# A change to a kernel

A Trainium2 kernel in raw Bass. Each change is traced through the code before it is run; then its result is given, and at the end why.

## The inputs

From the reference program:

~~~python
D_MODEL = 1024
BATCH = 1
SEQ = 256
DEPTH = 2
DEC_BATCH = 8
DEC_SEQ = 1
PAST_LEN = 2048
PAGE_SIZE = 128
N_BRANCH = 4
BRANCH_W = D_MODEL // N_BRANCH
RWKV_N = 64
RWKV_H = BRANCH_W // RWKV_N
RWKV_W_LORA = 32
RWKV_A_LORA = 32
RWKV_G_LORA = 64
RWKV_COLS = 3 * BRANCH_W + RWKV_W_LORA + RWKV_A_LORA + RWKV_G_LORA
RWKV_GN_EPS = 64e-5
ML_DH = 64
ML_H = BRANCH_W // ML_DH
ML_CONV = 4
GLA_H = 4
GLA_DV = BRANCH_W // GLA_H
GLA_DK = GLA_DV // 2
GLA_LORA = 16
GLA_TAU = 16.0
RG_BLOCKS = 4
RG_BW = BRANCH_W // RG_BLOCKS
RG_CONV = 4
RG_C = 8.0
CHUNK = 64
D_FF = 2816
N_EXPERTS = 8
TOP_K = 2
N_DENSE = (DEPTH + 1) // 2
N_MOE = DEPTH // 2
DN_ALPHA = (2 * DEPTH) ** 0.25
DN_BETA = (8 * DEPTH) ** -0.25
LN_EPS = 1e-5
IN_SIZES = (
    RWKV_COLS,
    2 * BRANCH_W,
    BRANCH_W,
    BRANCH_W,
    ML_H,
    ML_H,
    GLA_H * GLA_DK,
    GLA_H * GLA_DK,
    BRANCH_W,
    BRANCH_W,
    GLA_LORA,
    BRANCH_W,
    BRANCH_W,
    N_BRANCH * D_MODEL,
)
~~~

The reference program's inputs, by name, type and shape:

~~~text
x_prompt: float32 [1, 256, 1024]
x_sample: float32 [8, 1, 1024]
state_rwkv_shift: float32 [2, 8, 896]
state_rwkv_S: float32 [2, 8, 4, 64, 64]
state_mlstm_conv: float32 [2, 8, 3, 512]
state_mlstm_C: float32 [2, 8, 4, 64, 64]
state_mlstm_n: float32 [2, 8, 4, 64]
state_mlstm_m: float32 [2, 8, 4]
state_gla_S: float32 [2, 8, 4, 32, 64]
state_rglru_conv: float32 [2, 8, 3, 256]
state_rglru_h: float32 [2, 8, 256]
w_in: float32 [2, 1024, 7320]
b_in: float32 [2, 7320]
rwkv_mu: float32 [2, 896]
rwkv_w0: float32 [2, 256]
rwkv_w_up: float32 [2, 32, 256]
rwkv_a0: float32 [2, 256]
rwkv_a_up: float32 [2, 32, 256]
rwkv_g_up: float32 [2, 64, 256]
rwkv_k_k: float32 [2, 256]
rwkv_k_a: float32 [2, 256]
rwkv_r_k: float32 [2, 4, 64]
rwkv_ln_w: float32 [2, 256]
rwkv_ln_b: float32 [2, 256]
mlstm_conv_w: float32 [2, 4, 512]
mlstm_conv_b: float32 [2, 512]
mlstm_norm_w: float32 [2, 256]
gla_alpha_up: float32 [2, 16, 128]
gla_alpha_b: float32 [2, 128]
gla_norm_w: float32 [2, 256]
rglru_conv_w: float32 [2, 4, 256]
rglru_conv_b: float32 [2, 256]
rglru_wa: float32 [2, 4, 64, 64]
rglru_ba: float32 [2, 256]
rglru_wx: float32 [2, 4, 64, 64]
rglru_bx: float32 [2, 256]
rglru_lambda: float32 [2, 256]
w_branch: float32 [2, 4, 256, 1024]
w_out: float32 [2, 1024, 1024]
ln1_g: float32 [2, 1024]
ln1_b: float32 [2, 1024]
ffn_wg: float32 [1, 1024, 2816]
ffn_wu: float32 [1, 1024, 2816]
ffn_wd: float32 [1, 2816, 1024]
moe_router: float32 [1, 1024, 8]
moe_router_b: float32 [1, 8]
moe_wg: float32 [1, 8, 1024, 2816]
moe_wu: float32 [1, 8, 1024, 2816]
moe_wd: float32 [1, 8, 2816, 1024]
ln2_g: float32 [2, 1024]
ln2_b: float32 [2, 1024]
~~~

## The kernel

This version passes the check below. Parts that the changes do not touch are left out, as marked.

~~~python
from contextlib import ExitStack
import numpy as np
import concourse.bass as bass
from concourse import mybir
F32 = mybir.dt.float32
F32R = mybir.dt.float32r
I32 = mybir.dt.int32
U32 = mybir.dt.uint32
ALU = mybir.AluOpType
ACT = mybir.ActivationFunctionType
AX_X = mybir.AxisListType.X
P = 128
# ... lines 13 to 18 left out
NE = 8
CH = 64
NC = TP // CH
# ... lines 22 to 33 left out
FC = FF // 256
# ... lines 35 to 49 left out
    at, = (gate for gate, name in TAILS.items() if name == tail)
# ... lines 51 to 67 left out
ACT_FILL = {"u.tile5": 13, "rg.gates": 5, "rg.loga": 16, "rg.gelu_in": 1, "rg.var": 1, "ml.conv": 14, "ml.rows": 3,
# ... lines 69 to 80 left out
PAIR = 6 * FC
# ... lines 82 to 113 left out
    at = 0
# ... lines 115 to 118 left out
        PC[name] = at
        at += n
    return at
NPAR = _cols()
CC = {}
# ... lines 124 to 130 stand in the diff
    return at
NCON = _const_cols()
SCRATCH = -(-CC["bo"] // 8) * 8
def constants():
    c = np.zeros((P, NCON), np.float32)
    i = np.arange(P)
# ... lines 137 to 153 stand in the diff
    put("gy", np.concatenate([1.0 * (2 * j + t // 64 == s // 32) for j in range(2)], 1))
    put("gm", 1.0 * (i[:, None] // 32 == np.arange(256)[None] // 64))
    put("reset", np.tile(1.0 * (np.arange(TP) % CH != 0), (P, 1)))
    put("ones", np.ones((P, TP)))
    put("tri", 1.0 * (s < t))
    put("iota", np.tile(np.arange(P), (P, 1)))
    return c
class Steps:
    def __init__(self, nc, ctx, engine, table):
        self.engine = engine
        self.first, self.count, self.sem, self.fired, self.seen = {}, {}, {}, {}, {}
        for name, n in table:
# ... lines 166 to 169 left out
            self.first[name] = g, self.count[g]
# ... lines 171 to 174 left out
    def step(self, name, i=0):
        if RECORD:
            self.seen[name] = self.seen.get(name, 0) + 1
            return self.scratch, 1
        g, first = self.first[name]
        assert self.fired[g] % self.count[g] == first + i, (self.engine, name, i, self.fired[g], self.count[g], first)
        self.fired[g] += 1
        return self.sem[g], 1
    def at(self, name, l, i=0):
        if RECORD:
            return self.scratch, 1
        g, first = self.first[name]
        return self.sem[g], l * self.count[g] + first + i + 1
RECORD = False
PE_TABLE = (
# ... lines 190 to 194 left out
    ("rw.bonus", 1), ("rd.dsa", 1), ("rd.dy", 1), ("rw.turn", 1), ("rw.bk", 2),
    ("rw.l", 2), ("rw.p2", 2), ("rw.p4", 2), ("rw.p8", 2), ("rw.q", 2),
    ("rw.et", 2), ("rw.e", 6), ("rw.wt", 2), ("rw.z", 4), ("rw.s", 4),
# ... lines 198 to 200 left out
ACT_TABLE = (
# ... lines 202 to 205 left out
    ("rw.wa", 1), ("rw.g", 1), ("rw.ksqrt", 1), ("rw.exp", 1), ("rw.p2", 2),
    ("rw.p4", 2), ("rw.p8", 2), ("rw.et", 2), ("rw.wt", 2), ("n0.sq", 1),
# ... lines 208 to 210 left out
DVE_TABLE = (
    ("u.half", 1), ("lg.in", 1), ("rg.conv", 1), ("rg.loga", 1), ("rg.gelu_in", 1),
    ("rg.var", 1), ("rg.out", 1), ("ml.conv", 1), ("ml.rows", 1), ("ml.qk", 1),
# ... lines 214 to 220 left out
    ("rd.dy", 1), ("rd.dout", 1), ("rw.turned", 1), ("rw.bk", 2), ("rw.l", 2),
# ... lines 222 to 226 left out
def col(ap, n):
    return ap.unsqueeze(2).broadcast_to([ap.shape[0], ap.shape[1], n])
def mid(ap, n):
    return ap.unsqueeze(1).broadcast_to([ap.shape[0], n, ap.shape[1]])
def program(nc, A, O):
    with ExitStack() as ctx:
        where, end = {}, [SBUF_FIRST]
        def sb(name, shape, dt=F32, at=None):
# ... lines 235 to 241 left out
        act_of = Steps(nc, ctx, "act", ACT_TABLE)
# ... lines 243 to 268 left out
        con = sb("con", [P, NCON])
        par = sb("par", [P, NPAR])
        half = sb("half", [P, NPAR])
# ... lines 272 to 313 left out
        mW = ctx.enter_context(nc.psum_tensor("mW", [P, 4, 512], F32))
        WF = mW[:, :, :].rearrange("p a b -> p (a b)")
        def C(name, n=P, rows=P):
            return con[0:rows, CC[name]:CC[name] + n]
        mean_of, mean_of_half = (C(name, 1).broadcast_to([P, P]) for name in ("mean", "mean4"))
        def pc(name, i=0, lo=0, hi=P, src=par):
            return src[lo:hi, PC[name] + i:PC[name] + i + 1]
        def hc(name, i=0, lo=0, hi=P):
            return pc(name, i, lo, hi, half)
        class Area:
            def __init__(self, base, at=0):
                self.base, self.at = base, at
            def __call__(self, *shape, rows=P):
                n = int(np.prod(shape))
                assert self.at + n <= self.base.shape[1], (self.at + n, self.base.shape)
                a = self.base[0:rows, self.at:self.at + n]
                self.at += n
                if len(shape) > 1:
                    k = "abcd"[:len(shape)]
                    a = a.rearrange(f"p ({' '.join(k)}) -> p {' '.join(k)}", **dict(zip(k, shape)))
# ... lines 334 to 341 left out
        m0 = sm(TD, rows=P)[0:4, :]
        n_out = sm(2, 9)
        m_out = sm(9, rows=P)[0:4, :]
# ... lines 345 to 351 left out
        sq8 = SQ8[:, :, :].rearrange("p a b -> p (a b)")
        ar = Area(SCR)
# ... lines 354 to 359 left out
        ar = Area(SCR, 2 * LGN)
# ... lines 361 to 368 left out
        ar = Area(SCR, TAIL_AT + 64 + 1536)
# ... lines 370 to 376 left out
        ar = Area(SCR, 2 * LGN)
# ... lines 378 to 385 left out
        ar = Area(SCR, TAIL_AT + 64)
        GS, GXX = ar(TD, 64), ar(2, TD, 64)
        ar = Area(SCR)
        DL = ar(7, T)
        LW, AA, GG, TH = DL[:, 0:2, :], DL[:, 2:4, :], DL[:, 4:6, :], DL[:, 6, :]
        KKN, K4, RKV, NRM = ar(2, T), ar(2, T), ar(2, T), ar(2, T)
        AR = ar(2, 2, 2, P)
# ... lines 393 to 399 stand in the diff
        SS = ar(2, NC + 1, 64)
        assert ar.at <= 12416, ar.at
        ar = Area(SCR, 7 * T)
# ... lines 403 to 410 stand in the diff
        MOG, GGS = U[:, TMO:TMO + 2, :], U[:, TGG:TGG + 2, :]
        RGY = U[:, TRY:TRY + 2, :]
        GTH = U[:, TRX:TRX + 2, :]
        YW = sq8[:, 0:512].rearrange("p (a b) -> p a b", a=2)
        BRANCH = {RG: RGY, ML: MOG, GL: GGS, RW: U[:, TR:TR + 2, :]}
        HF, FTH = (V8[:, i:i + 4, :].rearrange("p (a b) t -> p a b t", a=2) for i in (0, 4))
        ar = Area(places)
# ... lines 418 to 426 left out
        ar = Area(con, SCRATCH)
# ... lines 428 to 430 left out
        ar = Area(V8[:, :, :].rearrange("p a b -> p (a b)"), 1024)
        HT, ETH = ar(2, 256), ar(2, 256)
        weights, last_user, landings, splits = [], {}, [0] * SLOTS, [0]
        class Weight:
            def __init__(self, source, slot, user, place=None):
# ... lines 436 to 440 left out
                self.raw, self.low = slots[:, slot, :], slots_rounded[:, slot, :]
                if place is not None:
# ... lines 443 to 448 left out
            def hi(self, half):
                return hi_done, 2 * self.split + half + 1
            def lo(self, half):
                return lo_done, 2 * self.split + half + 1
# ... lines 453 to 503 left out
        def _(sp):
            sp.dma_start(X[:, :, :], A["x"]).then_inc(x_in, 16)
            for i, w in enumerate(weights):
# ... lines 507 to 509 left out
                if i == 1:
                    sp.dma_start(con[:, :], A["const"]).then_inc(const_in, 16)
# ... lines 512 to 527 left out
            with sp.Fori(0, tail) as m:
                rows = [((m + ahead) & (NE // 2 - 1)) * PAIR for ahead in range(2)]
# ... lines 530 to 610 left out
        def moe_scalar(act, nact):
            def round_weights(m, j):
                act.wait_ge(*landed(m, j))
                act.wait_ge(*used(m, hi_user_before(j)))
                nact.activation(WH[:, HI_SLOT[j % PAIR], :], expert_slot(j), ACT.Copy).then_inc(weights_hi, 1)
            def keep_rows(n, part):
                act.wait_ge(rows_gathered, 2 * n + (part + 1))
                nact.activation(YE[:, 512 * part:512 * part + 512], mW[:, 3 - part, :], ACT.Copy).then_inc(rows_kept, 1)
            def round_tokens(n, u, part):
                act.wait_ge(gathered, 2 * n + (part + 1))
                nact.activation(XEH[:, u, 4 * part:4 * part + 4, :], mW[:, 3 - part, :].rearrange("p (k n) -> p k n", k=4),
                                ACT.Copy).then_inc(gather_kept, 1)
            for i in range(3):
                n = P if i < 2 else TD
                act.wait_ge(rows_turned, i + 1)
                nact.activation(XTH[0:n, i, :], TURNED[i][0:n, :], ACT.Copy).then_inc(rows_hi, 1)
# ... lines 627 to 636 left out
            nact.activation(YEH[:, :], X[:, 0:4, :].rearrange("p a b -> p (a b)")[:, 0:D], ACT.Copy).then_inc(down_kept, 1)
            def keep_turned(m, u, c, last=False):
# ... lines 639 to 644 left out
                nact.activation(HEH[:, b, :], mA[:, 2 + b, 0:256], ACT.Copy).then_inc(turned_hi, 1)
# ... lines 646 to 657 left out
            def experts(m, last):
                for u in range(2):
# ... lines 660 to 685 left out
                    nact.activation(YEH[:, :], WF[:, 0:1024], ACT.Identity, scale=GSLOT[:, u:u + 1]).then_inc(down_kept, 1)
# ... lines 687 to 693 left out
        def _(act):
            nact = nc.scalar
            linked = [0]
            def link(ins):
                linked[0] += 1
                ins.then_inc(act_link, 1)
                act.wait_ge(act_link, linked[0])
# ... lines 701 to 704 left out
            def round_x(half):
                tiles = slice(4 * half, 4 * half + 4)
                nact.activation(XH[:, tiles, :], X[:, tiles, :], ACT.Copy).then_inc(x_hi, 1)
# ... lines 708 to 710 left out
            for l in range(DEPTH):
# ... lines 712 to 715 left out
                act.wait_ge(*dve_of.at("u.half", l))
                def squares(name, tiles):
                    act.wait_ge(*dve_of.at(f"{name}.centred", l))
                    nact.activation(OT[:, tiles, :], OO[:, tiles, :], ACT.Square).then_inc(*act_of.step(f"{name}.sq"))
# ... lines 720 to 744 left out
                def streamed():
                    u = gate = split = 0
                    for n, item in enumerate(PAIRS):
                        while split < len(PAIRS) - PLAIN and split + PLAIN <= n + HI_AHEAD[split]:
# ... lines 749 to 752 left out
                            for half in range(2):
                                nact.activation(halves_of(w.rounded, half), halves_of(w.raw, half), ACT.Copy).then_inc(hi_done, 1)
# ... lines 755 to 774 left out
                def head_norm(name, tiles):
                    fill(f"{name}.centred")
                    act.wait_ge(*dve_of.at(f"{name}.centred", l))
                    nact.activation(OT[:, tiles, :], OO[:, tiles, :], ACT.Square).then_inc(*act_of.step(f"{name}.sq"))
# ... lines 779 to 808 left out
                fill("ml.rows")
                act.wait_ge(*dve_of.at("ml.rows", l))
# ... lines 811 to 857 left out
                nact.activation(GG, mW[:, 0:2, 0:T], ACT.Copy).then_inc(*act_of.step("rw.g"))
# ... lines 859 to 864 left out
                act.wait_ge(*dve_of.at("mt.dv", l))
                nact.activation(DW, LW[:, :, TP:T], ACT.Exp)
                nact.activation(EXPS[:, 0, :, :], RKV[:, :, 0:TP], ACT.Exp)
                nact.activation(EXPS[:, 1, :, :], RKV[:, :, 0:TP], ACT.Exp, scale=-1.0)
                nact.activation(EXPS[:, 2, :, :], BT, ACT.Exp).then_inc(*act_of.step("rw.exp"))
# ... lines 870 to 887 stand in the diff
                fill("rw.state3")
                act.wait_ge(*dve_of.at("rw.state", l, NC - 1))
                store(O["rS"][l], SS[:, :, NC, :])
                head_norm("n0", slice(0, 2))
                fill("rest")
                def norm(i):
                    nact.activation(lam4[:, 0:1], C("eps", 1), ACT.Sqrt)
# ... lines 895 to 902 left out
                    if l and i:
                        act.wait_ge(*pe_of.at("ln.var", l, i))
                        nact.activation(V8[:, 3, :], mW[:, 1, 0:T], ACT.Sqrt, bias=C("eps", 1)).then_inc(*act_of.step("ln.sqrt", i))
                    else:
# ... lines 907 to 909 left out
                        nact.activation(V8[:, 3, :], V8[:, 3, :], ACT.Sqrt, bias=C("eps", 1)).then_inc(*act_of.step("ln.sqrt", i))
# ... lines 911 to 919 left out
                    if l == 0 and i == 1:
                        for p in range(4):
                            act.wait_ge(*x_ready(l, i, p))
                        for half in range(2):
                            round_x(half)
                def round_ffn(i):
# ... lines 926 to 929 left out
                    nact.activation(w.rounded, w.raw, ACT.Copy).then_inc(hi_done, 2)
# ... lines 931 to 935 left out
                if l == DEPTH - 1:
                    act.wait_ge(*dve_of.at("ms.sum", l, 3))
                    for j in range(AHEAD):
                        act.wait_ge(*landed(0, j))
                        nact.activation(WH[:, HI_SLOT[j], :], expert_slot(j), ACT.Copy).then_inc(weights_hi, 1)
# ... lines 941 to 960 left out
        def moe_vector(dve, v, link, linked):
# ... lines 962 to 1014 left out
            def turned(n, u, bank=mW[:, 2, 0:T]):
                dve.wait_ge(placeT_pe, n + 1)
                v.tensor_reduce(GSLOT[:, u:u + 1], bank, AX_X, MAX)
                v.tensor_scalar(PLT[:, u, :], bank, 0.0, None, ALU.is_gt).then_inc(placeT_ready, 1)
            def add(n, i, bank=mW[:, 2:4, 0:T]):
                dve.wait_ge(scattered, n * KT + (i + 2))
                v.tensor_tensor(SQ8[:, i:i + 2, :], SQ8[:, i:i + 2, :], bank, ADD).then_inc(scatter_added, 1)
# ... lines 1022 to 1118 left out
        def _(dve):
            v = nc.vector
            linked = [0, 0]
            def link(ins):
                linked[0] += 1
                links[0] += 1
                own = linked[0]
                ins.then_inc(dve_link, 1)
                between[0](f"link{links[0]}")
                dve.wait_ge(dve_link, own)
            def done(ins, name, i=0):
                ins.then_inc(*dve_of.step(name, i))
                dve.wait_ge(*dve_of.at(name, layer[0], i))
# ... lines 1132 to 1148 left out
                v.tensor_copy(out[:, :, 0:2, 1:9], buf[:, :, 1:3, :])
                return v.tensor_copy(out[:, :, 2, 1:9], src[:, :, TP:T])
            def over_v(x):
                return x.unsqueeze(3).broadcast_to([P, x.shape[1], TD, 64])
            def unit():
# ... lines 1154 to 1159 stand in the diff
                linked[1] += 1
                ins.then_inc(tail_link, 1)
                return linked[1]
            def tail_of(name):
                l = layer[0]
# ... lines 1165 to 1193 left out
                if name == "ml.dnum rest":
# ... lines 1195 to 1199 left out
                    yield from named(v.tensor_tensor(OO[:, 2:4, TP:T], MDT[:, :, 2 * TD:3 * TD], den, MUL), "mt.out")
                if name == "ml.mean":
                    dve.wait_ge(*pe_of.at("n1.mean", l))
                    yield from named(v.tensor_tensor(OO[:, 2:4, :], OO[:, 2:4, :], pair_of(name, l)[:, :, 0:T], SUB), "n1.centred")
                n, tiles = ("n1", slice(2, 4)) if name[0:2] == "ml" else ("n2", slice(4, 6))
# ... lines 1205 to 1207 left out
                if name in ("ml.var rest", "gl.var rest"):
                    dve.wait_ge(*act_of.at(f"{n}.sqrt", l))
                    yield from linked_up(v.reciprocal(OT[:, tiles, :], OT[:, tiles, :]))
                    yield from linked_up(v.tensor_tensor(OO[:, tiles, :], OO[:, tiles, :], OT[:, tiles, :], MUL))
# ... lines 1212 to 1217 left out
                    tail_step(v.scalar_tensor_tensor(gate[:, 0, :], OO[:, tiles.start, :], pc(w, 0), gate[:, 0, :], MUL, MUL))
                    yield
                    yield from named(v.scalar_tensor_tensor(gate[:, 1, :], OO[:, tiles.start + 1, :], pc(w, 1), gate[:, 1, :],
# ... lines 1221 to 1263 left out
            def streamed():
                l, up, n, behind = layer[0], 0, 0, []
                for item in STREAM:
# ... lines 1267 to 1269 left out
                    if item[0] != "up":
# ... lines 1271 to 1273 left out
                        if n < len(PAIRS) and n >= PLAIN:
                            w = of_pair[l, n]
                            for half in range(2):
                                dve.wait_ge(*w.hi(half))
                                v.tensor_tensor(halves_of(w.low, half), halves_of(w.raw, half),
                                                halves_of(w.rounded, half).bitcast(F32), SUB).then_inc(lo_done, 1)
# ... lines 1280 to 1319 left out
            for l in range(DEPTH):
# ... lines 1321 to 1387 left out
                def row(k, lo=0, hi=TP):
                    return MR[0:4, k * T + lo:k * T + hi]
                v.tensor_tensor_scan(row(0), C("ones", TP, 4), f[:, 0:TP], 0.0, MUL, ADD)
                v.tensor_tensor_scan(row(1), f[:, 0:TP], ip[:, 0:TP], 0.0, ADD, MAX)
                link(v.tensor_tensor(row(5, 0, TD), f[:, TP:T], m0, ADD))
                link(v.tensor_tensor(row(1, TP, T), row(5, 0, TD), ip[:, TP:T], MAX))
                v.tensor_tensor(row(5, 0, TD), row(5, 0, TD), row(1, TP, T), SUB)
                v.tensor_tensor(row(5, TD, 2 * TD), ip[:, TP:T], row(1, TP, T), SUB)
                v.tensor_tensor(row(2), ip[:, 0:TP], row(0), SUB)
                v.tensor_tensor(row(3), row(0), row(1), SUB)
                done(v.tensor_copy(m_out, row(1, TP - 1, T)), "ml.rows")
# ... lines 1399 to 1406 left out
                done(v.tensor_copy(row(5, 2 * TD, 3 * TD), row(4, TP, T)), "ml.dec_rows")
# ... lines 1408 to 1426 left out
                done(v.tensor_tensor(OO[:, 2:4, 0:TP], mW[:, 0:2, 0:TP], MDEN[:, :, 0:TP], MUL), "ml.h")
# ... lines 1428 to 1434 left out
                def at_chunk(x, t):
                    return chunks4(x)[:, :, t:t + 1].broadcast_to([P, NC, CH])
                link(v.tensor_scalar(la, la, 1.0 / 16, None, MUL))
                link(v.tensor_tensor_scan(GB, C("reset", TP), la[:, 0:TP], 0.0, MUL, ADD))
# ... lines 1439 to 1456 left out
                v.tensor_copy(GVT, mW[:, 0, :].rearrange("p (a b) -> p a b", a=2))
                done(v.tensor_copy(GKT, mW[:, 1, 0:256].rearrange("p (a b) -> p a b", a=2)), "gl.turned")
                fill("gl.attn")
                dve.wait_ge(*pe_of.at("gl.attn", l))
# ... lines 1461 to 1467 stand in the diff
                v.memset(GSS[:, 0, :], 0.0)
                for e in range(2):
                    ins = v.tensor_tensor(GKV[:, e::2, :], mW[:, e, :].rearrange("p (c n) -> p c n", c=2), mid(C("gm", 256), 2), MUL)
                link(ins)
# ... lines 1472 to 1479 left out
                done(v.tensor_copy(OO[:, 4:6, 0:TP], mW[:, 2:4, 0:TP]), "gl.y")
# ... lines 1481 to 1519 left out
                for j in range(2):
                    ins = v.tensor_tensor_scan(RKV[:, j, 0:TP], C("reset", TP), LW[:, j, 0:TP], 0.0, MUL, ADD)
                link(ins)
                done(v.tensor_tensor(BT, RKV[:, :, 0:TP], LW[:, :, 0:TP], SUB), "rw.cum")
# ... lines 1524 to 1531 left out
                v.tensor_tensor(AR[:, :, :, 0, :], halves(KKN), halves(e_ex), MUL)
                v.tensor_tensor(AR[:, :, :, 1, :], halves(rr), halves(e_in), MUL)
# ... lines 1534 to 1536 left out
                link(v.tensor_tensor(BT, NRM[:, :, 0:TP], e_neg, MUL))
                for j in range(2):
                    plast = PLAST[:, j, :].unsqueeze(2).broadcast_to([P, NC, CH])
                    v.scalar_tensor_tensor(chunks4(B2[:, j, :]), chunks4(BT[:, j, :]), -1.0, plast, MUL, MUL)
# ... lines 1541 to 1546 left out
                for i, dst in enumerate((ATK, BTK, KTK, VTK)):
                    v.tensor_copy(dst, mW[:, i, :].rearrange("p (a b) -> p a b", a=2))
                done(v.memset(SS[:, :, 0, :], 0.0), "rw.turned")
                for g in range(2):
                    fill(f"rw.bk{g}")
# ... lines 1552 to 1570 stand in the diff
                        done(v.tensor_tensor(QT, QT, b2, ADD), f"rw.q{k}", g)
                    b1 = mW[:, 1, :].rearrange("p (a n) -> p a n", a=2)
                    b3 = mW[:, 3, :].rearrange("p (a n) -> p a n", a=2)
                    fill(f"rw.et{g}")
                    dve.wait_ge(*pe_of.at("rw.et", l, g))
# ... lines 1576 to 1580 left out
                    for c in (2 * g, 2 * g + 1):
# ... lines 1582 to 1584 left out
                        done(v.tensor_tensor(ZZ[q0:q0 + 64, g, :].rearrange("p (j e d) -> p e j d", e=2, j=2),
# ... lines 1586 to 1588 left out
                        fill(f"rw.s{c}")
                        dve.wait_ge(*pe_of.at("rw.s", l, c))
                        for j in range(2):
                            ins = v.scalar_tensor_tensor(SS[:, j, c + 1, :], SS[:, j, c, :], PLAST[:, j, c:c + 1],
                                                         mW[:, 0, 64 * j:64 * j + 64], MUL, ADD)
# ... lines 1594 to 1601 stand in the diff
                link(ins)
                link(v.tensor_tensor(OO[:, 0:2, :], OO[:, 0:2, :], kx, ADD))
                done(v.tensor_tensor(rr, OO[:, 0:2, :], GG, MUL), "rw.branch")
                fill("rest")
                def split_ffn(i):
                    w = of_ffn[i]
                    dve.wait_ge(*w.hi(1))
                    v.tensor_tensor(w.low, w.raw, w.rounded.bitcast(F32), SUB).then_inc(lo_done, 2)
                def finish(n, i, kind, name):
                    halves = [slice(0, 4), slice(4, 8)]
                    if i == 4:
                        dve.wait_ge(*pe_of.at("ln.mean", l, n))
                        v.tensor_tensor(SQ8[:, halves[0], :], SQ8[:, halves[0], :], mid(mW[:, 0, 0:T], 4), SUB)\
                            .then_inc(*dve_of.step("ln.centred", n))
                        done(v.scalar_tensor_tensor(SQ8[:, halves[1], :], X[:, halves[1], :], 2 * ALPHA, mid(mW[:, 0, 0:T], 4),
# ... lines 1617 to 1653 left out
                def norm(i):
                    pairs = [slice(2 * p, 2 * p + 2) for p in range(4)]
                    def centre(p):
                        return v.tensor_tensor(SQ8[:, pairs[p], :], SQ8[:, pairs[p], :], mid(shift_bank(l, i), 2), SUB)
                    def scale(p):
                        v.tensor_tensor(SQ8[:, pairs[p], :], SQ8[:, pairs[p], :], mid(V8[:, 3, :], 2), MUL)\
                            .then_inc(*dve_of.step("ln.scaled", 4 * i + p))
                    def shape(p):
# ... lines 1662 to 1730 left out
        def moe_tensor(pe, mm):
# ... lines 1732 to 1741 left out
                    ins = nc.tensor.transpose(mA[0:n, 2, NE * i:NE * i + NE], LT[0:NE, P * i:P * i + n], C("ident", NE, NE))
# ... lines 1743 to 1748 left out
                    ins = nc.tensor.transpose(TURNED[i][0:n, P * k:P * k + P], X[:, k, P * i:P * i + n], C("ident"))
# ... lines 1750 to 1766 left out
                    ins = nc.tensor.transpose(bank[:, P * i:P * i + m], PG[0:m, i, :], C("ident", m, m))
# ... lines 1768 to 1783 left out
                    ins = nc.tensor.transpose(mW[:, 3 - part, P * k:P * k + P], YE[:, f:f + P], C("ident"))
# ... lines 1785 to 1801 left out
                    ins = nc.tensor.transpose(mA[:, 2 + b, P * q:P * q + P], HT[:, b, P * q:P * q + P], C("ident"))
                ins.then_inc(hidden_turned, 1)
            def down(m, u, c, last):
                n, j, b2 = 2 * m + u, pos((0, u, c, 2), last), (FC * u + c) % 2
# ... lines 1806 to 1882 left out
        def _(pe):
            def mm(out, w, x, start=True, stop=True):
                return nc.tensor.matmul(out, w, x, start=start, stop=stop, skip_group_check=True)
            def turn(out, x, n=P):
                return nc.tensor.transpose(out, x, C("ident", n, n))
# ... lines 1888 to 1919 left out
            bo = C("bo")
            pe.wait_ge(x_in, 16)
            for l in range(DEPTH):
# ... lines 1923 to 1928 left out
                def tail_of(name):
# ... lines 1930 to 1941 left out
                    if name == "ml.dnum":
# ... lines 1943 to 1945 left out
                        mm(den[:, 8:16], bo, MDT[:, 1, TD:2 * TD]).then_inc(*pe_of.step("mt.dnum"))
                        yield
                    if name in ("ml.mean", "ml.var", "gl.var"):
                        first = 2 if name[0:2] == "ml" else 4
# ... lines 1950 to 1952 left out
                        else:
                            pe.wait_ge(*act_of.at("n1.sq" if first == 2 else "n2.sq", l))
# ... lines 1955 to 2049 left out
                pe.wait_ge(*dve_of.at("ml.rows", l))
# ... lines 2051 to 2055 left out
                def spread(bank, at, width, x):
                    for h in range(4):
                        j, p0 = h // 2, 64 * (h % 2)
# ... lines 2059 to 2066 left out
                for j in range(2):
                    for b in range(2):
# ... lines 2069 to 2076 left out
                        mm(mW[:, b, 256:384], C("ident"), C("neg"), False, True).then_inc(*pe_of.step("ml.logd", h))
# ... lines 2078 to 2080 left out
                    for at, s, t in ((0, slice(0, P), slice(0, TP)), (256, slice(P, TP), slice(P, TP))):
                        for b in range(2):
                            rows = slice(64 * b, 64 * b + 64)
# ... lines 2084 to 2088 left out
                for j in range(2):
                    for b, lhs in ((j, None), (2 + j, C("ones", 64))):
                        for c in range(2):
                            for e in range(2):
                                h, p0 = 2 * j + e, 64 * e
# ... lines 2094 to 2102 left out
                for j in range(2):
                    for c in range(2):
                        for e in range(2):
                            h, p0 = 2 * j + e, 64 * e
                            mm(mW[p0:p0 + 64, 0, P * j:P * j + 64], MKT[:, c, 64 * h:64 * h + 64],
                               MVT[:, c, 64 * h:64 * h + 64], c == 0, c == 1)
                    for c in range(2):
                        for e in range(2):
                            h, p0 = 2 * j + e, 64 * e
                            ins = mm(mW[p0:p0 + 64, 0, P * j + 64:P * j + 65], MKT[:, c, 64 * h:64 * h + 64], C("ones", 1),
# ... lines 2113 to 2140 left out
                for j in range(2):
                    for c2 in range(2):
                        for h in (2 * j, 2 * j + 1):
                            p0 = 64 * (h % 2)
                            mm(mW[p0:p0 + 64, 2 + j, P * c2:P * c2 + P], GVT[:, c2, 64 * h:64 * h + 64],
# ... lines 2146 to 2163 left out
                for j in range(2):
                    ins = mm(mW[:, 2 + j, 0:T], bo, NRM[:, j, :])
# ... lines 2166 to 2169 left out
                for j in range(2):
                    ins = mm(mW[:, j, 0:T], bo, RKV[:, j, :])
# ... lines 2172 to 2174 left out
                for c in range(2):
                    for j in range(2):
                        o = slice(256 * c + P * j, 256 * c + P * j + P)
                        turn(mW[:, 0, o], AR[:, j, c, 0, :])
                        turn(mW[:, 1, o], B2[:, j, P * c:P * c + P])
                        turn(mW[:, 2, o], K2[:, j, P * c:P * c + P])
                        ins = turn(mW[:, 3, o], U[:, TV + j, P * c:P * c + P])
# ... lines 2182 to 2187 stand in the diff
                    if g:
# ... lines 2189 to 2220 stand in the diff
                    fill(f"rw.p2{g}")
                    pe.wait_ge(*act_of.at("rw.p2", l, g))
                    four(0, P2T, P2)
                    four(1, P2, P2T)
                    four(2, P2, QT).then_inc(*pe_of.step("rw.p4", g))
                    fill(f"rw.p4{g}")
                    pe.wait_ge(*act_of.at("rw.p4", l, g))
                    pe.wait_ge(*dve_of.at("rw.q0", l, g))
                    four(0, P4T, P4)
                    four(2, P4, QT).then_inc(*pe_of.step("rw.p8", g))
                    fill(f"rw.p8{g}")
                    pe.wait_ge(*act_of.at("rw.p8", l, g))
                    pe.wait_ge(*dve_of.at("rw.q1", l, g))
                    four(2, P2, QT).then_inc(*pe_of.step("rw.q", g))
                    fill(f"rw.q2{g}")
                    pe.wait_ge(*dve_of.at("rw.q2", l, g))
                    four(0, NO, QT)
                    apply(1, QT, VW).then_inc(*pe_of.step("rw.et", g))
                    fill(f"rw.et{g}")
                    pe.wait_ge(*act_of.at("rw.et", l, g))
                    pe.wait_ge(*dve_of.at("rw.v0", l, g))
                    for k in range(3):
                        apply((3, 1, 3)[k], ET, YW if k else VW).then_inc(*pe_of.step("rw.e", 3 * g + k))
# ... lines 2244 to 2250 left out
                    for c in (2 * g, 2 * g + 1):
# ... lines 2252 to 2255 left out
                        for n in range(4):
                            e, j = divmod(n, 2)
                            ins = mm(mW[q0:q0 + 64, 1 + 2 * e, 64 * j:64 * j + 64], WT[64 * e:64 * e + 64, j, q0:q0 + 64],
                                     SS[64 * e:64 * e + 64, j, c, :])
# ... lines 2260 to 2262 left out
                        for h in range(4):
                            j, e = divmod(h, 2)
                            out = mW[64 * e:64 * e + 64, 0, 64 * j:64 * j + 64]
                            mm(out, KTK[q0:q0 + 64, g, 64 * h:64 * h + 64], VTK[q0:q0 + 64, g, 64 * h:64 * h + 64], True, False)
                            ins = mm(out, BTK[q0:q0 + 64, g, 64 * h:64 * h + 64],
                                     ZZ[q0:q0 + 64, g, 64 * h:64 * h + 64], False, True)
# ... lines 2269 to 2283 stand in the diff
                pe.wait_ge(*dve_of.at("rd.dout", l))
                head_norm("n0", (0, 1))
                fill("rest")
                pe.wait_ge(*dve_of.at("ms.sum", l, 3))
                for p in range(4):
# ... lines 2289 to 2313 left out
                if l == 0:
                    for p in range(4):
                        pe.wait_ge(x_lo, p + 3)
                        for part in range(2):
                            pe.wait_ge(*of_ffn[part].lo(1))
                            wh, wl = (w.rearrange("p (k n) -> p k n", k=KT) for w in (of_ffn[part].rounded, of_ffn[part].low))
                            for q in range(2):
                                for k in (2 * p, 2 * p + 1):
                                    for w, x in ((wh, XH), (wh, XL), (wl, XH)):
                                        ins = mm(ff_acc(0, 2 * part + q), w[:, k, P * q:P * q + P], x[:, k, :],
                                                 k == 0 and w is wh and x is XH, k == KT - 1 and w is wl)
# ... lines 2325 to 2327 left out
                    for c in range(1, FC):
                        if c >= 2:
                            pe.wait_ge(*dve_of.at("ff.hid", l, c - 2))
                        for part in range(2):
                            i = 2 * c + part
                            pe.wait_ge(*of_ffn[i].lo(1))
                            wh, wl = (w.rearrange("p (k n) -> p k n", k=KT) for w in (of_ffn[i].rounded, of_ffn[i].low))
                            for q in range(2):
                                for k in range(KT):
                                    for w, x in ((wh, XH), (wh, XL), (wl, XH)):
                                        ins = mm(ff_acc(c, 2 * part + q), w[:, k, P * q:P * q + P], x[:, k, :],
                                                 k == 0 and w is wh and x is XH, k == KT - 1 and w is wl)
                            ins.then_inc(*pe_of.step("ff.part", i))
                    pe.wait_ge(*dve_of.at("ff.hid", l, FC - 2))
                    for p in range(4):
                        for w in range(3):
# ... lines 2344 to 2347 left out
                            wh, wl = (x.rearrange("p (k n) -> p k n", k=KT) for x in (of_ffn[i].rounded, of_ffn[i].low))
                            for q in range(2):
                                if w == 0:
                                    free(numbers["d", l, 2 * p + q])
                                for k in tiles:
                                    for a, x in ((wh, HH), (wh, HL), (wl, HH)):
                                        ins = mm(acc("d", l, 2 * p + q), a[:, k % KT, P * q:P * q + P], x[:, k, :],
                                                 k == 0 and a is wh and x is HH, k == FT - 1 and a is wl)
# ... lines 2356 to 2367 left out
    rw, mqk, mv, mo, mi, mf, gq, gk, gv, gg, ga, rx, ry, gates = off[:14]
    cols = -np.ones((NM, P), np.int64)
    r = np.arange(P)
    for first, n, tile in ((rw, 7, 0), (mqk, 4, TMQ), (mv, 2, TMV), (mo, 2, TMO), (gq, 1, TGQ), (gk, 1, TGK),
                           (gv, 2, TGV), (gg, 2, TGG), (rx, 2, TRX), (ry, 2, TRY)):
# ... lines 2373 to 2469 left out
    return tuple(np.ascontiguousarray(a) for a in out)
# ... lines 2471 to 2480 left out
~~~

## The check

Each version is built for the chip and then run in the instruction-level simulator with its race detector on. The run must end, and the outputs must be finite and agree with the reference within bounds. A version can fail by a data race, a semaphore race, a deadlock, NaN or inf, wrong values, a read of memory that it has not written, or a refusal by the build. The simulator fills memory that was never written with NaN and refuses most reads of bytes that still belong to an earlier tile.

## Change 1, to the kernel above

~~~diff
--- before.py
+++ after.py
@@ -124,7 +124,7 @@
 def _const_cols():
     at = 0
     for name, n in (("ident", P), ("mean", 1), ("mean4", 1), ("ones", TP), ("tri", P), ("iota", P), ("eps", 1),
-                    ("bo", P), ("bom", P), ("mb", 256), ("mk", 256), ("ml16", P), ("mlo", P),
+                    ("bo", P), ("bom", P), ("mb", P), ("mk", P), ("ml16", 64), ("mlo", 64), ("upto", P),
                     ("i64", 64), ("neg", P), ("gv", 256), ("gy", 256), ("gm", 256), ("reset", TP)):
         CC[name] = at
         at += n
@@ -137,17 +137,20 @@
     s, t = i[:, None], i[None, :]
     def put(name, m):
         c[:m.shape[0], CC[name]:CC[name] + m.shape[1]] = m
-    b64, b16 = s // 64 == t // 64, s // 16 == t // 16
+    b64 = s // 64 == t // 64
     put("ident", np.eye(P))
     put("bo", b64 * 1.0)
     put("bom", b64 / 64.0)
     put("eps", np.full((P, 1), 4 * LN_EPS))
     put("mean", np.full((P, 1), 1.0 / D))
     put("mean4", np.full((P, 1), 2.0 / D))
-    put("mb", np.concatenate([-1.0 * (b16 & (s < t)), -1.0 * (b64 & (s <= t))], 1))
-    put("mk", np.concatenate([1.0 * (b64 & (s < t)), 1.0 * (b64 & (s <= t))], 1))
-    put("ml16", -1.0 * (b16 & (t < s)))
-    put("mlo", -1.0 * (b64 & ~b16 & (t < s)))
+    row, at = s % 64, np.arange(64)[None, :]
+    near = row // 16 == at // 16
+    put("mb", np.concatenate([-1.0 * (near & (row < at)), -1.0 * (row <= at)], 1))
+    put("mk", np.concatenate([1.0 * (row < at), 1.0 * (row <= at)], 1))
+    put("ml16", -1.0 * (near & (at < row)))
+    put("mlo", -1.0 * (~near & (at < row)))
+    put("upto", 1.0 * (b64 & (s <= t)))
     put("i64", 1.0 * (i[:, None] % 64 == np.arange(64)[None]))
     put("neg", np.where(s <= t, 0.0, -1e30))
     put("gv", np.concatenate([1.0 * (2 * j + s // 64 == t // 32) for j in range(2)], 1))
@@ -393,7 +396,7 @@
         BT, KTL, B2, K2 = ar(2, TP), ar(2, TP), ar(2, TP), ar(2, TP)
         DW, DKA, DKN, DK4 = ar(2, TD), ar(2, TD), ar(2, TD), ar(2, TD)
         ATK, BTK, KTK, VTK = ar(2, 256), ar(2, 256), ar(2, 256), ar(2, 256)
-        NB, MKS = ar(4, 256), ar(4, 256)
+        NB, MKS = ar(4, P), ar(4, P)
         VW = BIG[:, TRX * T:TRX * T + 512].rearrange("p (a b) -> p a b", a=2)
         WT = ar(2, P)
         ZZ = BIG[:, TGV * T:TGV * T + 512].rearrange("p (a b) -> p a b", a=2)
@@ -403,8 +406,8 @@
         DS, DX = ar(2, TD, 64), ar(2, TD, 64)
         DY = Area(SCR)(2, TD, 64)
         dead = BIG[:, TMQ * T:TMO * T]
-        ND, NO, P2, P2T = (dead[:, 512 * i:512 * i + 512].rearrange("p (a b) -> p a b", a=4) for i in range(4))
-        P4, P4T, QT, ET = (sq8[:, 512 * i:512 * i + 512].rearrange("p (a b) -> p a b", a=4) for i in range(4))
+        ND, NO, P2, P2T = (dead[:, 256 * i:256 * i + 256].rearrange("p (a b) -> p a b", a=4) for i in range(4))
+        P4, P4T, QT, ET = (sq8[:, 512 + 256 * i:512 + 256 * i + 256].rearrange("p (a b) -> p a b", a=4) for i in range(4))
         EXPS = dead[:, 0:3 * 512].rearrange("p (a b t) -> p a b t", a=3, t=TP)
         OO = V8[:, 0:6, :]
         OT = SQ8[:, 0:6, :]
@@ -870,18 +873,18 @@
                 for g in range(2):
                     fill(f"rw.p2{g}")
                     act.wait_ge(*pe_of.at("rw.p2", l, g))
-                    nact.activation(P2, mW[:, 0, :], ACT.Copy)
-                    nact.activation(P2T, mW[:, 1, :], ACT.Copy).then_inc(*act_of.step("rw.p2", g))
+                    nact.activation(P2, mW[:, 0, 0:256], ACT.Copy)
+                    nact.activation(P2T, mW[:, 1, 0:256], ACT.Copy).then_inc(*act_of.step("rw.p2", g))
                     fill(f"rw.p4{g}")
                     act.wait_ge(*pe_of.at("rw.p4", l, g))
-                    nact.activation(P4, mW[:, 0, :], ACT.Copy)
-                    nact.activation(P4T, mW[:, 1, :], ACT.Copy).then_inc(*act_of.step("rw.p4", g))
+                    nact.activation(P4, mW[:, 0, 0:256], ACT.Copy)
+                    nact.activation(P4T, mW[:, 1, 0:256], ACT.Copy).then_inc(*act_of.step("rw.p4", g))
                     fill(f"rw.p8{g}")
                     act.wait_ge(*pe_of.at("rw.p8", l, g))
-                    nact.activation(P2, mW[:, 0, :], ACT.Copy).then_inc(*act_of.step("rw.p8", g))
+                    nact.activation(P2, mW[:, 0, 0:256], ACT.Copy).then_inc(*act_of.step("rw.p8", g))
                     fill(f"rw.et{g}")
                     act.wait_ge(*pe_of.at("rw.et", l, g))
-                    nact.activation(ET, mW[:, 0, :], ACT.Copy).then_inc(*act_of.step("rw.et", g))
+                    nact.activation(ET, mW[:, 0, 0:256], ACT.Copy).then_inc(*act_of.step("rw.et", g))
                     fill(f"rw.wt{g}")
                     act.wait_ge(*pe_of.at("rw.wt", l, g))
                     nact.activation(WT, mW[:, 2, 0:256], ACT.Copy).then_inc(*act_of.step("rw.wt", g))
@@ -1154,6 +1157,10 @@
                 return C("i64", 64).unsqueeze(1).unsqueeze(1).broadcast_to([P, 2, TD, 64])
             def two(kind, l, i=0):
                 return pair_of(kind, l, i).rearrange("p j (b v) -> p j b v", b=TD)
+            def by_head(x):
+                return x.rearrange("p (e j) t -> p e j t", e=2)
+            def all_heads(mask):
+                return mask.unsqueeze(1).unsqueeze(1).broadcast_to([P, 2, 2, mask.shape[1]])
             def over_gv(x):
                 return x.unsqueeze(2).broadcast_to([P, TD, 64])
             def tail_step(ins):
@@ -1461,7 +1468,7 @@
                 for c2 in range(2):
                     ins = v.tensor_tensor(GAT[:, c2, :].rearrange("p (h t) -> p h t", h=4),
                                           mW[:, :, P * c2:P * c2 + P],
-                                          mid(con[:, CC["mk"] + P:CC["mk"] + 2 * P], 4), MUL)
+                                          mid(C("upto"), 4), MUL)
                 done(ins, "gl.attn")
                 fill("gl.kv")
                 dve.wait_ge(*pe_of.at("gl.kv", l))
@@ -1552,19 +1559,18 @@
                     dve.wait_ge(*pe_of.at("rw.bk", l, g))
                     if g:
                         dve.wait_ge(*pe_of.at("rw.y", l, 0))
-                    v.tensor_tensor(NB, WF[:, 0:1024].rearrange("p (h t) -> p h t", h=4), mid(C("mb", 256), 4), MUL)
-                    done(v.tensor_tensor(MKS, WF[:, 1024:2048].rearrange("p (h t) -> p h t", h=4), mid(C("mk", 256), 4), MUL),
-                         "rw.bk", g)
+                    v.tensor_tensor(by_head(NB), mW[:, 0:2, 0:256].rearrange("p e (j t) -> p e j t", j=2), all_heads(C("mb")), MUL)
+                    done(v.tensor_tensor(by_head(MKS), mW[:, 2:4, 0:256].rearrange("p e (j t) -> p e j t", j=2),
+                                         all_heads(C("mk")), MUL), "rw.bk", g)
                     fill(f"rw.l{g}")
                     dve.wait_ge(*pe_of.at("rw.l", l, g))
-                    for e in range(2):
-                        m2 = mW[:, e, 0:256].rearrange("p (h t) -> p h t", h=2)
-                        v.tensor_tensor(ND[:, 2 * e:2 * e + 2, :], m2, mid(C("ml16"), 2), MUL)
-                        v.tensor_tensor(NO[:, 2 * e:2 * e + 2, :], m2, mid(C("mlo"), 2), MUL)
-                    v.tensor_tensor(QT, NB[:, :, 0:P], mid(C("ident"), 4), ADD)
+                    low = mW[:, 0:2, 0:P].rearrange("p e (j t) -> p e j t", j=2)
+                    v.tensor_tensor(by_head(ND), low, all_heads(C("ml16", 64)), MUL)
+                    v.tensor_tensor(by_head(NO), low, all_heads(C("mlo", 64)), MUL)
+                    v.tensor_tensor(QT, NB[:, :, 0:64], mid(C("i64", 64), 4), ADD)
                     v.tensor_copy(VW[:, 0, :], ATK[:, g, :])
                     done(v.tensor_copy(VW[:, 1, :], mW[:, 2, 0:256]), "rw.l", g)
-                    b2 = mW[:, 2, :].rearrange("p (h t) -> p h t", h=4)
+                    b2 = mW[:, 2, 0:256].rearrange("p (h t) -> p h t", h=4)
                     for k in range(3):
                         fill(f"{('rw.p4', 'rw.p8', 'rw.q')[k]}{g}")
                         dve.wait_ge(*pe_of.at(("rw.p4", "rw.p8", "rw.q")[k], l, g))
@@ -1594,8 +1600,8 @@
                         done(ins, "rw.state", c)
                     fill(f"rw.y{g}")
                     dve.wait_ge(*pe_of.at("rw.y", l, g))
-                    done(v.tensor_copy(OO[:, 0:2, P * g:P * g + P], mW[:, 2, 0:256].rearrange("p (j t) -> p j t", j=2)),
-                         "rw.y", g)
+                    done(v.tensor_copy(OO[:, 0:2, P * g:P * g + P].rearrange("p j (c t) -> p c j t", c=2),
+                                       mW[:, 2:4, 0:P].rearrange("p c (j t) -> p c j t", j=2)), "rw.y", g)
                 head_norm(fill, "n0", slice(0, 2), 64e-5)
                 for j in range(2):
                     ins = v.tensor_scalar(OO[:, j, :], OO[:, j, :], pc("lnw", j), pc("lnb", j), MUL, ADD)
@@ -2182,6 +2188,9 @@
                 ins.then_inc(*pe_of.step("rw.turn"))
                 fill("rw.turned")
                 pe.wait_ge(*dve_of.at("rw.turned", l))
+                TILES = (0, 0), (1, 1), (0, 1), (1, 0)
+                def half(i):
+                    return slice(64 * i, 64 * i + 64)
                 for g in range(2):
                     tok = slice(P * g, P * g + P)
                     fill(f"rw.again{g}")
@@ -2189,32 +2198,34 @@
                         pe.wait_ge(*dve_of.at("rw.y", l, 0))
                     for j in range(2):
                         for first, w in ((0, BT), (2, KTL)):
-                            for e in range(2):
-                                rows = slice(64 * e, 64 * e + 64)
-                                ins = mm(mW[:, first + e, 256 * j:256 * j + 256], w[rows, j, tok],
-                                         AR[rows, j, g, :, :].rearrange("p a t -> p (a t)"))
+                            for c, e in TILES:
+                                ins = mm(mW[half(c), first + e, P * j:P * j + P].rearrange("p (a t) -> p a t", a=2),
+                                         w[half(e), j, tok][:, half(c)], AR[half(e), j, g, :, half(c)])
                     ins.then_inc(*pe_of.step("rw.bk", g))
                     fill(f"rw.bk{g}")
                     pe.wait_ge(*dve_of.at("rw.bk", l, g))
                     for j in range(2):
-                        for e in range(2):
-                            mm(mW[:, e, P * j:P * j + P], AR[64 * e:64 * e + 64, j, g, 0, :], BT[64 * e:64 * e + 64, j, tok])
+                        for c, e in TILES:
+                            mm(mW[half(c), e, 64 * j:64 * j + 64], AR[half(e), j, g, 0, half(c)], BT[half(e), j, tok][:, half(c)])
                     for n in range(4):
                         e, j = divmod(n, 2)
                         h = 2 * j + e
-                        ins = mm(mW[:, 2, 64 * h:64 * h + 64], MKS[:, n, 0:P], VTK[:, g, 64 * h:64 * h + 64])
+                        for c in range(2):
+                            ins = mm(mW[half(c), 2, 64 * h:64 * h + 64], MKS[half(c), n, 0:64], VTK[half(c), g, 64 * h:64 * h + 64])
                     ins.then_inc(*pe_of.step("rw.l", g))
                     fill(f"rw.l{g}")
                     pe.wait_ge(*dve_of.at("rw.l", l, g))
                     def four(bank, w, x):
                         for n in range(4):
-                            ins = mm(mW[:, bank, P * n:P * n + P], w[:, n, 0:P], x[:, n, 0:P])
+                            for c in range(2):
+                                ins = mm(mW[half(c), bank, 64 * n:64 * n + 64], w[half(c), n, 0:64], x[half(c), n, 0:64])
                         return ins
                     def apply(bank, w, x):
                         for n in range(4):
                             h = 2 * (n % 2) + n // 2
                             o = mW[:, bank, :].rearrange("p (a n) -> p a n", a=2)[:, :, 64 * h:64 * h + 64]
-                            ins = mm(o, w[:, n, 0:P], x[:, :, 64 * h:64 * h + 64])
+                            for c in range(2):
+                                ins = mm(o[half(c)], w[half(c), n, 0:64], x[half(c), :, 64 * h:64 * h + 64])
                         return ins
                     four(0, NB, ND)
                     four(1, ND, NB).then_inc(*pe_of.step("rw.p2", g))
@@ -2269,15 +2280,13 @@
                         ins.then_inc(*pe_of.step("rw.s", c))
                     for j in range(2):
                         for w, x in ((VTK, MKS), (ZZ, NB)):
-                            for e in range(2):
-                                h, n, p0 = 2 * j + e, 2 * e + j, 64 * e
-                                mm(mW[p0:p0 + 64, 2, P * j:P * j + P], w[:, g, 64 * h:64 * h + 64], x[:, n, P:2 * P],
-                                   w is VTK, False)
-                        for c in (0, 1):
-                            for e in range(2):
-                                p0 = 64 * e
-                                ins = mm(mW[p0:p0 + 64, 2, P * j + 64 * c:P * j + 64 * c + 64], SS[p0:p0 + 64, j, 2 * g + c, :],
-                                         AR[p0:p0 + 64, j, g, 1, 64 * c:64 * c + 64], False, c == 1)
+                            for c, e in TILES:
+                                h, n = 2 * j + e, 2 * e + j
+                                mm(mW[half(e), 2 + c, 64 * j:64 * j + 64], w[half(c), g, 64 * h:64 * h + 64],
+                                   x[half(c), n, 64:P], w is VTK, False)
+                        for c, e in TILES:
+                            ins = mm(mW[half(e), 2 + c, 64 * j:64 * j + 64], SS[half(e), j, 2 * g + c, :],
+                                     AR[half(e), j, g, 1, half(c)], False, True)
                     ins.then_inc(*pe_of.step("rw.y", g))
                 fill("rw.y1")
                 pe.wait_ge(*dve_of.at("rw.y", l, 1))
~~~

### Trace

1. The hunks, in order:
- `_const_cols`: `mb`, `mk` 256→128, `ml16`, `mlo` 128→64, new `upto` (128).
- `constants`: masks rebuilt on `row = s % 64`.
- `NB`, `MKS` become [P,4,128].
- `ND, NO, P2, P2T` become [P,4,64] in `dead[0:1024]`; `P4, P4T, QT, ET` sit in `sq8[512:1536]`.
- ScalarE copies read columns 0:256.
- Helpers `by_head`, `all_heads`.
- `gl.attn` mask becomes `upto`.
- VectorE `rw.bk`, `rw.l`, `b2` take new views.
- VectorE `rw.y` reads banks 2 and 3.
- PE `TILES`, `half`; `rw.bk`, `rw.l`, `four`, `apply` become 64×64 matmuls.
- PE `rw.y` writes bank `2 + c`.
No semaphore step is added or removed.

2. Constants. The five columns total 512 against 768, so `NCON` falls by 256 and `SCRATCH` stays. `Area(con, SCRATCH)` has 256 fewer columns; its contents are in lines left out. `upto` is `b64 & (s <= t)`, the old second half of `mk`, so `gl.attn` is unchanged. Each `put` width equals its new column width.

3. SBUF aliasing. `NB` and `MKS` shrink by 1024 in total, so `assert ar.at <= 12416` holds more easily. `P2` now lies on `EXPS[:, 1]` (512:1024). ScalarE writes it after PE `rw.p2`, which follows VectorE `rw.l`, which follows the VectorE reads of the exponentials made before `rw.turned`. The new `sq8` views lie inside the old 0:2048, are disjoint from each other and from `YW` (0:512). Each is written under its own name before use: `QT` in `rw.l`, `P4`/`P4T` in `rw.p4`, `ET` in `rw.et`.

4. `rw.bk`. For j=0, first=0, (c,e)=(0,0): bank 0, partitions 0–63, columns 0:128, rows 0–63. (1,1): bank 1, partitions 64–127, rows 64–127. (0,1): bank 1, partitions 0–63, rows 64–127. (1,0): bank 0, partitions 64–127, rows 0–63. Bank `first + e` always receives row tile e. With j=1 (columns 128:256), all of `mW[:, 0:4, 0:256]` is written before VectorE reads it. Slot n = 2e+j agrees with `by_head`. The layout (a t) matches the two 64-column halves of `mb` and `mk`.

5. `rw.l`, `four`, `apply`. The first group writes bank e from row tile e, columns 64j, which covers `low = mW[:, 0:2, 0:P]`. The `MKS`/`VTK` group, `four` and `apply` pair row tile c with output partitions `half(c)`. The two row tiles share a bank but write partitions 0–63 and 64–127, so different quadrants. Each is a single start-and-stop matmul, so cleared written-bits harm nothing. Columns 0:256 are fully written for n=0..3, which is what ScalarE and `b2` read. `i64` is the per-chunk identity that `QT` needs.

6. `rw.y` values. Output `mW[half(e), 2 + c, 64j:64j+64]` sums `VTK`ᵀ`MKS[..., 64:P]`, `ZZ`ᵀ`NB[..., 64:P]` and `SS[.., 2g + c]`ᵀ`AR`. `start` is set only for `w is VTK`, once per (bank, half) and j. The j=1 start clears bits only after the j=0 group has ended. The copy maps `p c (j t)` to `p j (c t)`, so the arithmetic is right.

7. Bank 3 as a new target. Its last printed writer is `rw.z` with e=1, read by VectorE into `ZZ`. The `rw.s` matmuls read `ZZ`; their wait is in lines left out, unchanged. The later overwrite by `rw.bk` g=1 is held by `pe.wait_ge(*dve_of.at("rw.y", l, 0))`, and the end by the wait on `rw.y` 1.

8. Row tiles in `rw.y`. Does one bank × quadrant receive two row tiles with nothing between them? For j=0, as (row tile, bank, partitions):
- `VTK` and then `ZZ`, operands `w[half(c), ...]`: (0,2,0–63), (1,3,64–127), (0,2,64–127), (1,3,0–63).
- `SS`, operands `SS[half(e), ...]`: (0,2,0–63), (1,3,64–127), (1,2,64–127), (0,3,0–63).
For (c,e)=(0,1), bank 2, partitions 64–127, columns 0:64 is written by row tile 0 and four instructions later accumulated by row tile 1. For (1,0), bank 3, partitions 0–63 gets row tile 1 and then row tile 0. At j=1 the `VTK` matmul (0,1) writes bank 2, partitions 64–127 from row tile 0, four instructions after the row-tile-1 write. All are 64×64 tiles of one tiling mode. The only increment is `ins.then_inc(*pe_of.step("rw.y", g))` after both j trips, and the block contains no wait.

9. What the rule says. The Trainium skill, "PSUM — Partial Sum Buffer", states that different row tiles may not access one bank at the same time, that software must synchronise them, and that two such writes of one tiling mode into one bank × quadrant raised the collision error. The Trainium skill, "TensorE: Matmul & The Clock Gate", states that matmuls start and end in program order but that different row tiles overlap, a few nanoseconds apart. Program order therefore does not separate the pair. The intervening matmul (1,1) occupies the same array tile as the `SS` (0,1) matmul and may delay it in practice, but that is timing, not a semaphore.

10. The old block for comparison. Its `VTK`/`ZZ` matmuls used all 128 rows, a different tiling, and its `SS` matmuls kept row tile e on partitions `64e`. No quadrant saw two 64-row tiles. The printed `rw.z` loop sends row tile e to bank `1 + 2 * e`, which also keeps them apart. The mixed-row accumulation is new with this change.

11. Legality. The matmul outputs start at partition 0 or 64, both operands start on the same partition, and N ≤ 128. Each VectorE op has at most one PSUM input and at most three free dimensions, the form that `unit()` already builds. No operand rule is broken.

12. Weighing. Shapes, masks and written-bits close on printed lines, and so do the cross-engine waits apart from those in lines left out, such as the one of `rw.s`. The shrunken `con` scratch cannot be totalled. The open fault is in `rw.y`: writes from row tiles 0 and 1 into the same bank and quadrants (bank 2, partitions 64–127; bank 3, partitions 0–63) with no synchronisation, issued on every schedule from layer 0, g=0. A pass remains possible if the intervening same-tile matmul counts as ordering. The forecast is a PSUM bank conflict reported as a data race.

Verdict before the run: it fails with a data race (chance of passing: 40 in 100).

### Result

The version failed with a data race.

~~~text
PsumBankConflict: PSUM bank conflict (core 0): PE WRITE(mW) and the earlier PE WRITE(mW) both use PSUM bank 6, partitions 64-95, and nothing orders them: the earlier instruction is PE instruction #1455 and engine PE is only synchronized with PE instructions through #1439. PSUM collision: two Tensor Engine matmuls from different row tiles (stationary operands at SBUF partitions 0 and 64, tiling mode 64x64) write the same PSUM bank quadrant (partitions 64-127 and 64-127) without ordering. The PE array runs different row tiles of one tiling mode concurrently; on trn2 this is NRT error 1004 (PSUM_COLLISION) at 4 or more fp32 columns per matmul and silently wrong sums at 1-2 columns.
Prior Instruction I-8620 :  PE Matmult out=[dt.float32@mW_set+132096:[[2048, 64], [1, 64]]] in=[dt.float32@SCR_64_set+9464:[[12416, 64], [1, 64]], dt.float32@BIG_63_set+4816:[[11088, 64], [1, 64]]] start_tensor_calc=False stop_tensor_calc=False tile_size=(64, 64) tile_position=(0, 64) 
Current Instruction I-8624 :  PE Matmult out=[dt.float32@mW_set+132096:[[2048, 64], [1, 64]]] in=[dt.float32@SCR_64_set+798712:[[12416, 64], [1, 64]], dt.float32@SCR_64_set+805048:[[12416, 64], [1, 64]]] start_tensor_calc=False stop_tensor_calc=True tile_size=(64, 64) tile_position=(64, 64) 
~~~

## Trying a fix

Step 8 found it. Prior I-8620 is the `ZZ` matmul (0,1) at tile position (0, 64); current I-8624 is the `SS` matmul (0,1) at (64, 64). Both write `mW` bank 2, named bank 6; #1455 lies beyond #1439.

~~~diff
--- before.py
+++ after.py
@@ -1602,5 +1602,5 @@
                     dve.wait_ge(*pe_of.at("rw.y", l, g))
                     done(v.tensor_copy(OO[:, 0:2, P * g:P * g + P].rearrange("p j (c t) -> p c j t", c=2),
-                                       mW[:, 2:4, 0:P].rearrange("p c (j t) -> p c j t", j=2)), "rw.y", g)
+                                       mW[:, 2:4, P:2 * P].rearrange("p c (j t) -> p c j t", j=2)), "rw.y", g)
                 head_norm(fill, "n0", slice(0, 2), 64e-5)
                 for j in range(2):
@@ -2269,4 +2269,8 @@
                             ins = mm(mW[q0:q0 + 64, 1 + 2 * e, 64 * j:64 * j + 64], WT[64 * e:64 * e + 64, j, q0:q0 + 64],
                                      SS[64 * e:64 * e + 64, j, c, :])
+                        for j in range(2):
+                            for e in range(2):
+                                ins = mm(mW[half(e), 2 + c % 2, P + 64 * j:P + 64 * j + 64], SS[half(e), j, c, :],
+                                         AR[half(e), j, g, 1, half(c % 2)], j == 0, False)
                         ins.then_inc(*pe_of.step("rw.z", c))
                         fill(f"rw.s{c}")
@@ -2283,9 +2287,6 @@
                             for c, e in TILES:
                                 h, n = 2 * j + e, 2 * e + j
-                                mm(mW[half(e), 2 + c, 64 * j:64 * j + 64], w[half(c), g, 64 * h:64 * h + 64],
-                                   x[half(c), n, 64:P], w is VTK, False)
-                        for c, e in TILES:
-                            ins = mm(mW[half(e), 2 + c, 64 * j:64 * j + 64], SS[half(e), j, 2 * g + c, :],
-                                     AR[half(e), j, g, 1, half(c)], False, True)
+                                ins = mm(mW[half(e), 2 + c, P + 64 * j:P + 64 * j + 64], w[half(c), g, 64 * h:64 * h + 64],
+                                         x[half(c), n, 64:P], False, w is ZZ)
                     ins.then_inc(*pe_of.step("rw.y", g))
                 fill("rw.y1")
~~~

The `SS` products now precede the `rw.z` increment, so the wait for `ZZ` separates them from the `VTK` and `ZZ` matmuls. Columns 128:256 spare the `rw.z` result in bank 3, and only j=0 starts, so no partial sum is lost. The risks are left-out lines: the increment must likely hang on `ins`, bank 2 must be free after `WT`, and no fill may write it. These look likely, so a pass is favoured. Chance of passing: 80 in 100.

The patched version passed the check.

The run confirms that the reported pair and any conflict behind it are gone in the simulator; the patched version was not run on a chip. The patch cures the fault and keeps the 64×64 matmuls. VectorE's read for `ZZ` now waits for the `SS` products too. The increment needed no guess: the context of the patch's own diff prints `ins.then_inc(*pe_of.step("rw.z", c))`. The PE wait for `ZZ`, on which the separation rests, stands in left-out lines. Another mend would be a PE wait for its own finished matmuls between the `ZZ` and `SS` matmuls of each j, and again before the `VTK` matmuls of j=1; it was not run.

## Why change 1 failed

The rule comes from the Trainium skill, "PSUM — Partial Sum Buffer", and the message agrees: different row tiles of one tiling mode must not write one bank quadrant unsynchronised. In the earlier passing kernel `VTK`/`ZZ` used all 128 rows, and `SS` kept row tile e on partitions `p0`.

By that page a chip raises error 1004 at four or more columns, and these have 64. Whether the three matmuls in between would keep the pair apart in time is not run.

The trace in hindsight. The forecast was right, by the right cause. Step 8 decided it.

The result settles the doubt of steps 9 and 12: the check does not count the intervening same-tile matmul as ordering. The patched version keeps the smaller `con` scratch, so that doubt from step 2, which rested on left-out lines, closes; so does step 7's unseen `rw.s` wait. The two sibling conflicts of step 8 (bank 3, partitions 0–63, and the j=1 `VTK` write) were not reported, and the patched version has neither.

To carry over. When matmuls are split into row tiles, list for each PSUM bank and quadrant which row tile writes it between two waits. Where two row tiles of one tiling mode write the same bank and quadrant, whether they accumulate or not, put a semaphore wait on the first write's completion between them, or send them to different banks or quadrants. Program order does not separate row tiles.
